# A change to a kernel

A Trainium2 kernel in raw Bass. Each change is traced through the code before it is run; then its result is given, and at the end why.

## The inputs

From the reference program:

~~~python
D_MODEL = 1024
BATCH = 1
SEQ = 512
DEPTH = 1
CHUNK = 64
Q_BLOCK = 128
ROPE_THETA = 500000.0
EPS = 1e-6
NEG = -1e30
MLA_HEADS = 8
MLA_Q_LORA = 384
MLA_KV_LORA = 256
MLA_NOPE = 64
MLA_ROPE = 32
MLA_V = 64
DSA_HEADS = 8
DSA_HEAD_DIM = 64
DSA_ROT = DSA_HEAD_DIM // 4
IDX_HEADS = 8
IDX_DIM = 64
IDX_ROT = IDX_DIM // 4
DSA_TOPK_MAX = 256
N_GROUPS = 8
EXPERTS_PER_GROUP = 4
N_EXPERTS = N_GROUPS * EXPERTS_PER_GROUP
EXPERT_FF = 256
TOPK_IN_GROUP = 2
IN_SIZES = (
    MLA_Q_LORA,
    MLA_KV_LORA,
    MLA_ROPE,
    DSA_HEADS * DSA_HEAD_DIM,
    DSA_HEADS * DSA_HEAD_DIM,
    DSA_HEADS * DSA_HEAD_DIM,
    IDX_HEADS * IDX_DIM,
    IDX_DIM,
    IDX_HEADS,
    D_MODEL,
    D_MODEL,
)
IN_WIDTH = sum(IN_SIZES)
DEPTH_2 = 2
HEAD_DIM = 128
ROT_DIM = HEAD_DIM // 4
DIL_PAIRS = ((128, 1), (512, 4), (2048, 16))
N_GROUPS_2 = len(DIL_PAIRS)
A_HEADS = D_MODEL // HEAD_DIM
A_WIDTH = A_HEADS * HEAD_DIM
A_QKV = N_GROUPS_2 * A_WIDTH
B_KEY = 128
B_VAL = 128
def setup_inputs(seed=0):
    out = dict(first_inputs(seed))
    for name, value in second_inputs(seed + 1).items():
        if name != "x":
            out[name + "_2"] = value
    return out
def setup_inputs(seed=0):
    import zlib
    import numpy as np
    out = dict(_drawn_inputs(seed))
    spreads = {}
    factors = {'mla_q_norm_g': 3.529,
     'mla_kv_norm_g': 2.89,
     'b_router_group': 4.009,
     'b_router_expert': 4.466,
     'q_gain_a_2': 8.0,
     'k_gain_a_2': 8.0,
     'mem_norm_gain_2': 8.0,
     'mem_q_gain_2': 8.0,
     'mem_k_gain_2': 8.0,
     'o_gain_b_2': 8.0}
    for name, (base, spread) in spreads.items():
        noise = np.random.default_rng([zlib.crc32(name.encode()), seed]).standard_normal(out[name].shape)
        drawn = base * np.exp(spread * noise) if base else spread * noise
        out[name] = __import__('jax').numpy.asarray(drawn.astype(out[name].dtype))
    for name, factor in factors.items():
        out[name] = (out[name] * factor).astype(out[name].dtype)
    return out
~~~

## The kernel

This version passes the check below. Parts that the changes do not touch are left out, as marked.

~~~python
from contextlib import ExitStack
import numpy as np
import concourse.bass as bass
from concourse import mybir
F32 = mybir.dt.float32
F32R = mybir.dt.float32r
I32 = mybir.dt.int32
ALU = mybir.AluOpType
ACT = mybir.ActivationFunctionType
AX = mybir.AxisListType
P = 128
T, D = 512, 1024
NT, KD = T // P, D // P
# ... lines 14 to 21 left out
TOPK = min(256, T // 4)
# ... lines 23 to 26 left out
MH = 4
HD = 128
C_CQ, C_CKV, C_KR, C_QB, C_KB, C_VB, C_QI, C_KI, C_WI, C_GA, C_GB = np.cumsum(
    [0, 384, 256, 32, 512, 512, 512, 512, 64, 8, 1024]).tolist()
def shape_constants():
    parts, at, n = [], {}, 0
    def add(name, a):
        nonlocal n
        a = np.ascontiguousarray(a, np.float32).reshape(P, -1)
        at[name] = (n, a.shape[1])
        parts.append(a)
        n += a.shape[1]
    p = np.arange(P)
    add("ident", np.eye(P))
    chunk_mask = np.where((p[None, :] // 64) <= (p[:, None] // 64), 0.0, NEG)
    add("cmask", np.concatenate([np.zeros((P, 384)), chunk_mask], 1))
    pos = (np.arange(NT)[None, :] * P + p[:, None]).astype(np.float32)
    for name, rot in (("A", 32), ("B", 16)):
        half = rot // 2
        inv = np.float32(THETA) ** (-np.arange(half, dtype=np.float32) * np.float32(2.0) / np.float32(rot))
        ang = pos[:, :, None] * inv.astype(np.float32)[None, None, :]
# ... lines 48 to 53 stand in the diff
    add("iota_s", np.broadcast_to(np.arange(P), (P, P)))
    add("empty", 513 + p[:, None])
    add("tok1", pos + 1)
    add("mod4", p[:, None] % 4 == p[None, 0:4])
    add("by4", np.concatenate([np.zeros((P, 96)), p[:, None] // 4 == p[None, 0:32], np.zeros((P, 96))], 1))
    moe_end = n
    dp = 4 * (p[:, None] - p[None, :])
    add("wmask", np.stack([np.where((dp + d >= 0) & (dp + d <= 128), 0.0, NEG)
                           for d in (3, 2, 1, 0, -1, -2, -3)], 1))
    add("dmask", np.stack([np.where(p[None, :] <= p[:, None], 0.0, NEG),
                           np.where((p[None, :] <= p[:, None]) & ((p[:, None] - p[None, :]) % 4 == 0), 0.0, NEG)], 1))
    inv2 = np.float32(THETA) ** (-np.arange(0, 32, 2, dtype=np.float32) / np.float32(32))
    add("inv2", np.broadcast_to(inv2, (P, 16)))
# ... lines 67 to 72 left out
    add("lmask", np.stack(levels, 1))
    sg = np.ones(T)
    sg[::64] = 0.0
    add("seg", np.broadcast_to(sg, (P, T)))
    return np.concatenate(parts, 1), at, (base_end, moe_end, dil_end, n)
CONST, CAT, (C_BASE, C_MOE, C_DIL, C_ALL) = shape_constants()
def build(nc, A, out):
    ctx = ExitStack()
    with ctx:
# ... lines 82 to 91 left out
        AT_hi = sb("AT_hi", [P, 12, T], F32R)
        AT_lo = sb("AT_lo", [P, 12, T], F32R)
# ... lines 94 to 98 left out
        pb = ctx.enter_context(nc.psum_tensor("pb", [P, 8, 512], F32))
        ACC = [pb[:, i, :] for i in range(4)]
        TP = [pb[:, 4 + i, :] for i in range(2)]
        SC = [pb[:, 6 + i, :] for i in range(2)]
        x_mid = nc.dram_tensor("x_mid", (T, D), F32, kind="Internal").ap()
        x_all = nc.dram_tensor("x_all", (T, D), F32, kind="Internal").ap()
        x_moe = nc.dram_tensor("x_moe", (T + P, D), F32, kind="Internal").ap()
        x_mid2 = nc.dram_tensor("x_mid2", (T, D), F32, kind="Internal").ap()
        top = [0]
        marks = {}
        def take(n, *shape, **kw):
# ... lines 110 to 112 left out
            return view(a, n, *shape)
        def view(a, n, *shape):
            v = arena[:, a:a + n]
            if len(shape) <= 1:
                return v
            names = "abcd"[:len(shape)]
            return v.rearrange("p (" + " ".join(names) + ") -> p " + " ".join(names),
                               **{k: m for k, m in zip(names, shape)})
        stat_at = [0]
        def stat(n):
            a = stat_at[0]
            stat_at[0] += n
            assert stat_at[0] <= 720
            return small[:, a:a + n]
        base0 = take(C_BASE)
        def const(name, where, first):
            a, n = CAT[name]
            return where[:, a - first:a - first + n]
# ... lines 131 to 136 stand in the diff
        g_moe = gains[:, 61:69]
        g_fin = gains[:, 53:61]
        g_mix, g_cq, g_ckv, g_ffn = gains[:, 0:8], gains[:, 8:11], gains[:, 11:13], gains[:, 13:21]
        g_n2 = [gains[:, 21:29], gains[:, 29:37]]
        g_mem = [gains[:, 37:45], gains[:, 45:53]]
        AT_mem_hi, AT_mem_lo = (a[:, 8:12, :].rearrange("p a b -> p (a b)").rearrange("p (k m) -> p k m", k=KD)
                                for a in (AT_hi, AT_lo))
        phase0 = top[0]
        pieces = []
        chunks = []
        CH = {}
        def chunk(name, srcs, n, at, k, per, nt=NT, mem=False, order=None, bank=0):
# ... lines 149 to 158 left out
            chunks.append(dict(first=first, count=k // per, n=n, at=at, per=per, nt=nt, mem=mem, bank=bank))
# ... lines 160 to 250 left out
        TPU, ntp = {}, [0]
        def tpu(name, n):
            TPU[name] = ntp[0]
            ntp[0] += n
        for name, n in (("n1", 8), ("cq", 3), ("ckv", 2), ("qa", 8), ("ka", 8), ("mla", 32), ("oa", 4),
                        ("qi", 4), ("ki", 1), ("qkb", 8), ("dsa", 32), ("ob", 4), ("y", 8), ("mem0", 8), ("h2", 8)):
# ... lines 257 to 294 left out
        tp_ready = S("tp_ready")
# ... lines 296 to 301 left out
        cqkv = view(phase0, 2688, NT, 672)
        top[0] = phase0 + 4096
        qk_tok = take(3072, NT, H8, 96)
        qaT = take(4096, H8, T)
        kaT = take(4096, H8, T)
# ... lines 307 to 309 left out
        att_pt = [work[:, 2048:2560], work[:, 2560:3072]]
        o_tok = qk_tok.rearrange("p a b c -> p (a b c)")[:, 0:2048].rearrange("p (t c) -> p t c", t=NT)
        ropetmp = work[:, 0:2048]
        a0 = phase0
        k_tok = view(a0, 2048, NT, 512)
        kidup = view(a0 + 2048, 512, NT, P)
        idx0 = view(a0 + 2688, 1024, NT, 256)
        v_tok = view(a0 + 4096, 2048, NT, 512)
        score = view(a0 + 6144, 1536, 3, 512)
        q_tok = view(a0 + 20480, 2048, NT, 512)
        idx1 = view(a0 + 22528, 1312, NT, 328)
        rope_b = [view(a0 + 23840 + 256 * t, 256) for t in range(3)] + [view(a0 + 3712, 256)]
# ... lines 322 to 328 stand in the diff
        gb = [view(a0 + 12576, 2048, NT, 512),
              view(a0 + 8480, 2048, NT, 512)]
        x1 = view(a0, 4096, NT, D)
        work2 = view(y_pos + 4096, 3072)
        assert y_pos + 4096 + 3072 <= n_arena
        s_sb2 = [work2[:, 512 * i:512 * i + 512] for i in range(2)]
        pt2 = [work2[:, 2048:2560], work2[:, 2560:3072]]
        rel = [work2[:, 0:512], work2[:, 512:1024]]
        tk = work2[:, 1024:1536]
        wi_s = stat(32).rearrange("p (t h) -> p t h", t=NT)
        max8 = stat(8)
        def norm_cols(n):
            return dict(ss=stat(n), ms=stat(n), rt=stat(n), rs=stat(n))
# ... lines 342 to 347 left out
        fin_ss, n2_ss, both_inv, both_rs, n2_rs, fin_tmp = stat(4), stat(4), stat(8), stat(8), stat(4), stat(4)
        sqrt_ready = stat(1)
        rs_perm = stat(4)
        rs_mod4 = stat(16).rearrange("p (t r) -> p t r", t=NT)
        far_at = stat_at[0]
        qk_n = norm_cols(12)
        q_rs = [stat(12).rearrange("p (t g) -> p t g", t=NT) for _ in range(2)]
        k_rs = stat(12).rearrange("p (t g) -> p t g", t=NT)
        gl_n = norm_cols(32)
        att_mx, att_nm, att_l, att_rl = stat(12), stat(4), stat(4), stat(4)
        LAST = [SC[0], SC[1], ACC[2], ACC[3]]
        w_slot = lambda buf, p, i: buf[:, i, 0:slot_cols(p)]
# ... lines 360 to 374 stand in the diff
        c_moe = take(C_MOE - C_BASE)
        before, iota_g, iota_s, empty, tok1, mod4, by4 = (const(k, c_moe, C_BASE) for k in ("before", "iota_g", "iota_s", "empty", "tok1",
                                                                                            "mod4", "by4"))
        h2T = take(4096, KD, T)
        gen_d = view(top[0], 2048, 2, D)
        gen_d_end = top[0] + 2048
        w_rt = take(KD * 40, KD, 40)
        b_rt = take(40)
        lg = take(NT * 40, NT, 40)
        rt = take(840)
        rankhot = take(NT * P, NT, P)
# ... lines 386 to 396 left out
        y_last = view(top[0], 1024)
# ... lines 398 to 404 left out
        def route(*shape):
            n = int(np.prod(shape))
# ... lines 407 to 410 left out
            return a if len(shape) == 1 else a.rearrange("p (" + " ".join(names) + ") -> p " + " ".join(names),
                                                         **dict(zip(names, shape)))
# ... lines 413 to 417 left out
        put = take(T)
        gen_at = top[0]
        gen_sil = take(1024, 2, T)
        gen_hid = take(1024, 2, T)
# ... lines 422 to 433 left out
        mem_at = a0 + 19712
        assert mem_at >= moe_top
        assert mem_at + 2304 + 2048 <= n_arena
        held = [view(at + 1024 * i, 1024) for at, n in ((mem_at + 2304, 2), (gen_at, 2), (big_at + 2048, 2)) for i in range(n)]
        memx = [view(mem_at, 2048, 2, D), take(2048, 2, D)]
        junkD = view(top[0], 1024)
        km_tok = [view(mem_at, 1024, 2, 512), take(1024, 2, 512)]
        vm = [view(mem_at + 1024, 1024, 2, 512), take(1024, 2, 512)]
        kmT = take(1024, MH, MEM)
        qm_tok = take(2048, NT, 512)
        qmT = take(2048, MH, T)
        mg = [view(mem_at + 2048, 256), take(256)]
# ... lines 446 to 455 left out
        c_dil = view(dil_at, C_DIL - C_MOE)
        wmask, dmask, inv2 = (const(k, c_dil, C_MOE) for k in ("wmask", "dmask", "inv2"))
        qkg = view(n_arena - 896, 768, 3, 2, P)
        cos2 = view(n_arena - 128, 64, NT, 16)
        sin2 = view(n_arena - 64, 64, NT, 16)
        rot = view(dil_at - 260, 260)
        top[0] = l2_0 + (C_DIL - C_MOE) + 896
        qT = take(3072, 2, 3, T)
        kT = take(3072, 2, 3, T)
# ... lines 465 to 475 left out
        n3x = view(phase0, 4096, NT, D)
        res2 = view(l2_0 + (C_DIL - C_MOE) + 896, 4096, NT, D)
# ... lines 478 to 480 left out
        lmask, seg = (const(k, c_gla, C_DIL) for k in ("lmask", "seg"))
# ... lines 482 to 491 left out
        lq = take(2048, 4, T)
        lk = take(2048, 4, T)
        lf = take(2048, 4, T)
        lv = take(2048, NT, 512)
        G64 = take(2048, 4, T)
        kq = [take(T) for _ in range(5)]
        res3 = view(at_lq + 2048, 4096, NT, D)
# ... lines 499 to 508 left out
        lAs = [view(lA_at, 2048, NT, T), lA]
        diags = [view(at, 2560, NT, 640)[:, :, 0:P] for at in (lA_at, at_ltok)]
# ... lines 511 to 515 left out
        def dil_unit(hd, r):
# ... lines 517 to 519 left out
            return dict(s=[(DS[0], q(0), kT[:, b, 0, :], wmask[:, (3 - r) * P:(7 - r) * P], sc(0)),
# ... lines 521 to 524 left out
        DS = [SC[0], SC[1][:, 0:P], SC[1][:, P:2 * P]]
        D_OUT = SC[1][:, 2 * P:3 * P]
# ... lines 527 to 546 left out
        def mem_pair(l, i):
            h, q = i // 2, 2 * (i % 2)
            return dict(q=[qmT[:, h, P * t:P * t + P] for t in (q, q + 1)], k=kmT[:, h, :],
                        scale=ns[f"qm{l}"]["rs"].rearrange("p (q h) -> p h q", h=MH)[:, h, q:q + 2],
# ... lines 551 to 569 left out
        def _(sp):
            for t in range(NT):
                sp.dma_start(xr[:, t, :], A["x"][0, t * P:t * P + P, :]).then_inc(S(f"x_in{t}"), 16)
            def load(p):
# ... lines 574 to 577 left out
                dst = raw_slot(p).rearrange("p (k n) -> p k n", k=per)
                share = 96 // len(loads)
                for c0, w, src in loads:
                    sp.dma_start(dst[:, :, c0:c0 + w], src).then_inc(raw_loaded(p)[0], share)
# ... lines 582 to 597 left out
        def wait_tp_read(eng, name, n):
            for par in range(2):
                last = max(u for u in range(TPU[name], TPU[name] + n) if u % 2 == par) if n > 1 or TPU[name] % 2 == par else None
# ... lines 601 to 614 left out
        def _(pool):
            chain = [0]
            def link(ins):
                chain[0] += 1
                ins.then_inc(S("pool_step"), 1)
                pool.wait_ge(S("pool_step"), chain[0])
            def rope(x1, x2, cos, sin, tmp, shape):
                n = int(np.prod(shape))
                v = [tmp[:, i * n:i * n + n].rearrange("p (t h c) -> p t h c", t=shape[0], h=shape[1]) for i in range(4)]
                bc = lambda a: a.unsqueeze(2).broadcast_to([P] + list(shape))
                c, s = bc(cos), bc(sin)
                pool.tensor_tensor(v[0], x1, c, ALU.mult)
                pool.tensor_tensor(v[1], x2, s, ALU.mult)
                pool.tensor_tensor(v[2], x2, c, ALU.mult)
                link(pool.tensor_tensor(v[3], x1, s, ALU.mult))
                pool.tensor_tensor(x1, v[0], v[1], ALU.subtract)
                return pool.tensor_tensor(x2, v[2], v[3], ALU.add)
# ... lines 632 to 637 stand in the diff
                for i, w in enumerate(("mem_q_gain_2", "mem_k_gain_2")):
                    pool.dma_start(mg[l][:, P * i:P * i + P], A[w][l:l + 1, :].broadcast_to([P, P])).then_inc(S(f"memx{l}"), 16)
            for t in range(NT):
                wait_read(pool, "cqkv1", t)
            kr = cqkv[:, :, 640:672].unsqueeze(2)
            rope(kr[:, :, :, 0:16], kr[:, :, :, 16:32], ropeA[0], ropeA[1], ropetmp[:, 1024:1280], (NT, 1, 16)
                 ).then_inc(S("kr_rot"), 1)
            for i in range(2):
                for t in range(NT):
                    wait_read(pool, f"uq{i}", t)
                q = qk_tok[:, :, 4 * i:4 * i + 4, :]
# ... lines 649 to 676 left out
            pool.dma_start(c_moe, A["const"][:, C_BASE:C_MOE]).then_inc(S("moe_in"), 16)
# ... lines 678 to 684 left out
            for i in range(2):
# ... lines 686 to 689 left out
                pool.dma_start(rows_of(x_moe[0:T])[:, :, half], x1[:, :, half]).then_inc(S("x_moe_in"), 16)
# ... lines 691 to 711 left out
            pool.dma_start(c_dil, A["const"][:, C_MOE:C_DIL]).then_inc(S("dil_in"), 16)
# ... lines 713 to 718 left out
            with pool.If(pool.value_load(flag[0:1, 0:1], min_val=0, max_val=T) > 0):
# ... lines 720 to 744 left out
            pool.dma_start(c_gla, A["const"][:, C_DIL:C_ALL]).then_inc(S("gla_in"), 16)
# ... lines 746 to 770 left out
        def _(act):
            his = [0]
            def feed(p):
# ... lines 774 to 778 left out
                act.activation(w_slot(whi, p, p % SPL), raw_slot(p), ACT.Copy).then_inc(hi_done, 1)
# ... lines 780 to 784 left out
            def evac(name, dst, func=ACT.Copy, scale=1.0, fed=False, rows=None, row_scale=None):
# ... lines 786 to 788 left out
                for t in range(chunks[j]["nt"]):
# ... lines 790 to 792 left out
                    d = dst(t)
# ... lines 794 to 797 left out
                    act.activation(d, src, func, scale=scale if row_scale is None else row_scale[:, t:t + 1]).then_inc(acc_free[bank], 1)
                if not fed:
                    after(j)
            def hi(name, i, dst, src, gain=None):
                act.wait_ge(tp_ready, TPU[name] + i + 1)
                act.activation(dst, src, ACT.Copy, scale=1.0 if gain is None else gain).then_inc(act_hi, 1)
            def tcopy(name, i, dst, src, scale=1.0):
                u = TPU[name] + i
                act.wait_ge(tp_ready, u + 1)
                act.activation(dst, src, ACT.Copy, scale=scale).then_inc(tp_free[u % 2], 1)
            def tb(name, i):
                return TP[(TPU[name] + i) % 2]
# ... lines 810 to 816 left out
            def memory_heads(l, tiles):
                U0 = AU[f"mat{l}"]
                def exponentials(i):
# ... lines 820 to 823 left out
                    for s, x in enumerate(pair(SC[U % 2])):
                        e = act.activation(pair(u["sb"])[s], x, ACT.Exp, bias=pair_nm[U % 2][:, s:s + 1], scale=u["scale"][:, s:s + 1],
                                           accum_out=pair_l[U % 2][:, s:s + 1])
                    e.then_inc(att_p, 1)
                def out_of_psum(i):
                    u, U, tu = mem_pair(l, i), U0 + i, TPU[f"mat{l}"] + i
                    act.wait_ge(att_o, U + 1)
                    act.wait_ge(att_r, U + 1)
                    for s in range(2):
                        o = act.activation(u["o"][s], TP[tu % 2][:, P * s:P * s + P], ACT.Copy, scale=pair_rl[U % 3][:, s:s + 1])
# ... lines 834 to 844 left out
            def attention_beside(name, unit, n, tiles, kept):
                U0 = AU[name]
                def out_of_psum(i):
                    u, U, tu = unit(i), U0 + i, TPU[name] + i
                    act.wait_ge(att_o, U + 1)
                    act.wait_ge(att_r, U + 1)
                    act.activation(u["o"], TP[tu % 2][:, 0:u["dv"]], ACT.Copy, scale=att_rl[:, U % 4:U % 4 + 1]
                                   ).then_inc(tp_free[tu % 2], 1)
                for i in range(n + 1):
                    if i < n:
                        u, U = unit(i), U0 + i
                        act.wait_ge(att_m, U + 1)
                        s = u["sb"][U % len(u["sb"])][:, 0:u["kw"]]
                        act.activation(s, s, ACT.Exp, bias=att_nm[:, U % 4:U % 4 + 1],
                                       accum_out=att_l[:, U % 4:U % 4 + 1]).then_inc(att_p, 1)
                    for ended, dst, at in kept:
                        if i in at:
                            t = at.index(i)
                            wait_acc(act, CH[ended], t)
                            act.activation(dst[:, t, :], ACC[t], ACT.Copy, scale=n1_rs[:, t:t + 1]).then_inc(acc_free[t], 1)
# ... lines 865 to 869 left out
            def head_norm(name, chunk, tok, nt, dst, sq):
# ... lines 871 to 875 left out
                root(name, dst)
# ... lines 877 to 882 left out
            def memory_hi(l, ks=range(KD)):
                for k in ks:
                    hi(f"mem{l}", k, AT_mem_hi[:, k, :], tb(f"mem{l}", k)[:, 0:MEM], g_mem[l][:, k:k + 1])
            def memory_stage(l):
                name = f"n{l + 2}"
                j = CH[f"mkv{l}1"]
                if l:
                    for k in range(KD):
                        hi(name, k, AT_hi[:, k, :], tb(name, k), g_n2[l][:, k:k + 1])
# ... lines 892 to 899 left out
                for t in range(NT):
                    wait_acc(act, j, t)
                    act.activation(qm_tok[:, t, :], ACC[t], ACT.Copy, scale=1.0 if l else rs_perm[:, t:t + 1]).then_inc(acc_free[t], 1)
                    for h in ((), (0,), (1,), (2, 3))[t]:
                        tcopy(f"km{l}", h, kmT[:, h, :], tb(f"km{l}", h)[:, 0:MEM])
# ... lines 905 to 908 left out
                for h in range(MH):
                    tcopy(f"qm{l}", h, qmT[:, h, :], tb(f"qm{l}", h))
                memory_heads(l, BESIDE_MEM[l])
            def gate_out(l, c, tmp):
                j = CH[f"gate{l}{THIRDS[l][c]}"]
                for t in range(NT):
# ... lines 915 to 918 left out
                    act.activation(tmp[n % len(tmp)], ACC[t][:, :], ACT.Silu, scale=rs_perm[:, t:t + 1]).then_inc(acc_free[t], 1)
            def gate_tanh(c, t):
# ... lines 921 to 923 left out
                act.activation(gate_tmp[c][t], ACC[t], ACT.Tanh, scale=0.5).then_inc(S("tanh"), 1)
            def gated_hi(l, c, ks=range(4)):
                if c == 1:
                    wait_used(act, f"gate{l}{THIRDS[l][2]}")
                for k in ks:
                    hi(f"y{l}{c}", k, AT_hi[:, (8 + 4 * c + k) % 12, :], tb(f"y{l}{c}", k))
            act.dma_start(base0, A["const"][:, 0:C_BASE]).then_inc(S("consts"), 16)
# ... lines 931 to 941 left out
            act.activation(gains[:, 0:61], SC[0][:, 0:61], ACT.Copy).then_inc(S("gains_ready"), 1)
            act.wait_ge(S("gains_ready"), 1)
            for k in range(KD):
                hi("n1", k, AT_hi[:, k, :], tb("n1", k), g_mix[:, k:k + 1])
# ... lines 946 to 961 left out
            for k in range(3):
                hi("cq", k, AT_hi[:, 8 + k, :], tb("cq", k), g_cq[:, k:k + 1])
# ... lines 964 to 974 left out
            for k in range(2):
                hi("ckv", k, AT_hi[:, 8 + k, :], tb("ckv", k), g_ckv[:, k:k + 1])
            evac("idx1", lambda t: idx1[:, t, :], rows="n1")
            evac("uv", lambda t: v_a[:, t, :], rows="ckv")
            for h in range(H8):
                tcopy("qa", h, qaT[0:96, h, :], tb("qa", h)[0:96, :])
            evac("uk", lambda t: qk_tok[:, t, :, 0:64], rows="ckv")
            for h in range(H8):
                tcopy("ka", h, kaT[0:96, h, :], tb("ka", h)[0:96, :])
                if h % 4 == 3:
                    feed(chunks[CH["qkvb0"]]["first"] + h // 4 + SPL)
            attention_beside("mla", mla_unit, 32, BESIDE_MLA,
                             (("qkvb0", q_tok, (8, 9, 10, 11)), ("qkvb1", k_tok, (28, 29, 31, 32))))
            j = CH["qkvb2"]
            for k in range(4):
                hi("oa", k, AT_hi[:, 8 + k, :], tb("oa", k))
            feed(chunks[j]["first"] + SPL)
# ... lines 992 to 1000 stand in the diff
                    wait_acc(act, j, i - 2)
                    act.activation(v_tok[:, i - 2, :], ACC[i - 2], ACT.Copy, scale=n1_rs[:, i - 2:i - 1]).then_inc(acc_free[i - 2], 1)
            after(j)
            for n in range(24):
                kw = P * (n // 8 + 2)
                act.wait_ge(S("idx_mm"), n + 1)
                if n >= 2:
                    act.wait_ge(S("idx_add"), n - 1)
                act.activation(rel[n % 2][:, 0:kw], SC[n % 2][:, 0:kw], ACT.Relu, scale=0.125).then_inc(S("idx_relu"), 1)
                if n:
                    nm, q, t = BESIDE_INDEX[n - 1]
                    if nm == "ga0" and q == 3:
                        wait_acc(act, CH["ga0"], t)
                        act.activation(y1[:, t, 0:512], ACC[t], ACT.Sigmoid, scale=n1_rs[:, t:t + 1]).then_inc(acc_free[t], 1)
# ... lines 1015 to 1018 left out
            for t in range(NT):
                wait_acc(act, j, t)
                act.activation(y1[:, t, 512:1024], ACC[t], ACT.Sigmoid, scale=n1_rs[:, t:t + 1]).then_inc(acc_free[t], 1)
# ... lines 1022 to 1027 left out
            for k in range(4):
                hi("ob", k, AT_hi[:, 8 + k, :], tb("ob", k))
                wait_acc(act, CH["gb1"], k)
                act.activation(gb[1][:, k, :], ACC[k], ACT.Copy, scale=n1_rs[:, k:k + 1]).then_inc(acc_free[k], 1)
# ... lines 1032 to 1039 left out
            for k in range(4):
                hi("y", k, AT_hi[:, k, :], tb("y", k))
            after(CH["ob1"])
            j = CH["out0"]
            for k in range(4, KD):
                hi("y", k, AT_hi[:, k, :], tb("y", k))
# ... lines 1046 to 1061 left out
            for k in range(4):
                tcopy("h2", k, h2T[:, k, :], tb("h2", k), g_ffn[:, k:k + 1])
# ... lines 1064 to 1066 left out
            for k in (4, 6):
                tcopy("h2", k, h2T[:, k, :], tb("h2", k), g_ffn[:, k:k + 1])
# ... lines 1069 to 1078 left out
            def gathered(g, i):
                act.wait_ge(tp_ready, TPU["moe"] + 2 * g + i + 1)
                for k in range(4):
                    r = act.activation(xg_hi[g % 2][:, 4 * i + k, :], tb("moe", 2 * g + i)[:, k * P:k * P + P], ACT.Copy,
                                       scale=g_moe[:, 4 * i + k:4 * i + k + 1])
                r.then_inc(act_hi, 1)
            def silu(n):
# ... lines 1086 to 1090 left out
                act.activation(sg_sb[n % 2], ACC[n % 2][:, 0:FF], ACT.Silu, scale=slot_rs[:, n // EPG:n // EPG + 1]).then_inc(S("silu"), 1)
            def hidden_hi(n):
                act.wait_ge(S("hd_t"), n + 1)
                act.activation(hd_hi[n % 2], SC[n % 2][:, 0:FF], ACT.Copy).then_inc(S("hd_hi"), 1)
# ... lines 1095 to 1097 left out
            for n in range(NEXP):
# ... lines 1099 to 1103 left out
                if n == NEXP - 2:
                    tcopy("put", 0, put, tb("put", 0))
# ... lines 1106 to 1117 left out
            act.activation(y_last[:, 0:512], ACC[2], ACT.Copy).then_inc(S("y_last"), 1)
            feeds("dn", NEXP - 1, (1,))
            act.wait_ge(S("flag_in"), 1)
            with act.If(act.value_load(flag[0:1, 0:1], min_val=0, max_val=T) > 0):
                for k in range(KD):
                    act.wait_ge(S("gen_t"), k + 1)
                    act.activation(h2T[:, k, :], TP[k % 2], ACT.Copy, scale=g_ffn[:, k:k + 1]).then_inc(S("gen_h"), 1)
# ... lines 1125 to 1141 left out
            for k in range(KD):
                hi("n2", k, AT_hi[:, k, :], tb("n2", k), g_n2[0][:, k:k + 1])
# ... lines 1144 to 1147 left out
                if k == 5:
                    for t in range(2):
                        wait_acc(act, j, t)
                        act.activation(vm[0][:, t, :], ACC[t], ACT.Copy).then_inc(acc_free[t], 1)
# ... lines 1152 to 1159 left out
            for hd in range(9):
                for i in range(12):
                    step, r = attention_step(i)
                    if hd:
# ... lines 1164 to 1169 left out
                        elif step == "output":
                            act.wait_ge(att_o, U + 1)
                            act.wait_ge(att_r, U + 1)
                            act.activation(u["o"], D_OUT, ACT.Copy, scale=att_rl[:, U % 4:U % 4 + 1]).then_inc(att_done, 1)
# ... lines 1174 to 1185 left out
                    if q == 3:
                        for t in range(NT):
                            wait_acc(act, j, t)
                            if nm == "v":
                                act.activation(v2[:, hd % 2, t, :], ACC[t][:, 0:384], ACT.Copy, scale=rs_perm[:, t:t + 1]).then_inc(acc_free[t], 1)
                            else:
                                if t >= 2 or n:
                                    act.wait_ge(S("qk_red"), NT * n + t - 1)
                                act.activation(sqs[t % 2], ACC[t][:, 0:384], ACT.Square, scale=rs_perm[:, t:t + 1]).then_inc(S("qk_sq"), 1)
                    name, dst = (f"dq_{hd}", qT) if i == 6 else (f"dk_{hd}", kT)
                    if i in (6, 10):
                        for g in (0, 1):
                            tcopy(name, g, dst[:, hd % 2, g, :], tb(name, g))
# ... lines 1199 to 1203 left out
                    if i in (6, 10):
                        tcopy(name, 2, dst[:, hd % 2, 2, :], tb(name, 2))
# ... lines 1206 to 1228 left out
            act.activation(lb1, lbl[:, 1, :], ACT.Sigmoid, scale=-1.0).then_inc(S("lb_ready"), 1)
# ... lines 1230 to 1237 left out
            for hh in range(2):
# ... lines 1239 to 1245 left out
                for i in range(4):
                    u = TPU[f"fl{hh}"] + i
                    act.wait_ge(tp_ready, u + 1)
                    act.activation(lf[:, i, :], TP[u % 2], ACT.Sigmoid)
                    act.activation(lk[:, i, :], TP[u % 2], ACT.Sigmoid, scale=-1.0).then_inc(tp_free[u % 2], 1)
# ... lines 1251 to 1257 left out
                for i in range(4):
                    tcopy(f"ql{hh}", i, lq[:, i, :], tb(f"ql{hh}", i))
# ... lines 1260 to 1272 left out
                def head_out(H):
                    act.wait_ge(S("gl_o"), H + 1)
                    act.activation(mix[:, :, P * H:P * H + P], TP[H % 2].rearrange("p (t c) -> p t c", t=NT),
                                   ACT.Copy).then_inc(S("gl_od"), 1)
# ... lines 1277 to 1313 left out
        def _(dve):
            chain, los = [0], [0]
            def link(ins):
                chain[0] += 1
                ins.then_inc(S("dve_step"), 1)
                dve.wait_ge(S("dve_step"), chain[0])
# ... lines 1320 to 1333 left out
            def lo(name, i, dst, src, hi, gain=None):
                u = TPU[name] + i
                los[0] += 1
                dve.wait_ge(act_hi, los[0])
                if gain is None:
                    r = dve.tensor_tensor(dst, src, hi.bitcast(F32), ALU.subtract)
                else:
                    r = dve.scalar_tensor_tensor(dst, src, gain, hi.bitcast(F32), ALU.mult, ALU.subtract)
                r.then_inc(tp_free[u % 2], 1)
            def tb(name, i):
                return TP[(TPU[name] + i) % 2]
# ... lines 1345 to 1354 left out
            def row_norm(name, nt, width, rows, dst=None):
                dve.wait_ge(norm_ss, so_far(name, 1, nt))
                mean(name, ns[name], width)
                for t in range(nt):
                    dve.tensor_scalar((dst or rows)(t), rows(t), ns[name]["rs"][:, t:t + 1], None, ALU.mult
# ... lines 1360 to 1384 left out
            def memory_heads(l, tiles):
                U0 = AU[f"mat{l}"]
                def maxima(i):
                    u, U = mem_pair(l, i), U0 + i
                    dve.wait_ge(att_s, U + 1)
                    link(dve.tensor_reduce(pair_mx[U % 2], SC[U % 2].rearrange("p (u k) -> p u k", u=2), AX.X, ALU.max))
                    dve.scalar_tensor_tensor(pair_nm[U % 2], pair_mx[U % 2], -1.0, u["scale"], ALU.mult, ALU.mult).then_inc(att_m, 1)
                maxima(0)
                maxima(1)
                for i in range(8):
                    u, U, tu = mem_pair(l, i), U0 + i, TPU[f"mat{l}"] + i
# ... lines 1396 to 1399 left out
                    dve.wait_ge(tp_ready, tu + 1)
# ... lines 1401 to 1407 left out
            def attention_beside(name, unit, n, tiles, between):
                U0 = AU[name]
                def maxima(i):
                    u, U = unit(i), U0 + i
                    r, kw = U % 4, u["kw"]
                    nm, mx = att_nm[:, r:r + 1], att_mx[:, 3 * r:3 * r + 1]
                    dve.wait_ge(att_s, U + 1)
                    link(dve.tensor_tensor_reduce(u["sb"][U % len(u["sb"])][:, 0:kw], SC[U % 2][:, 0:kw], u["mask"], u["scale"],
# ... lines 1416 to 1418 left out
                for i in range(n):
                    u, U, tu = unit(i), U0 + i, TPU[name] + i
# ... lines 1421 to 1425 left out
                    dve.wait_ge(tp_ready, tu + 1)
                    dve.tensor_copy(pt[:, 0:u["kw"]], TP[tu % 2][:, 0:u["kw"]]).then_inc(att_c, 1)
# ... lines 1428 to 1434 left out
            def accumulate(name, dst, fed=0):
                j = CH[name]
                during(j, fed)
                for t in range(NT):
                    wait_acc(dve, j, t)
                    d = dst(t)
# ... lines 1441 to 1444 left out
            def memory_lo(l, ks=range(KD)):
                for k in ks:
                    lo(f"mem{l}", k, AT_mem_lo[:, k, :], tb(f"mem{l}", k)[:, 0:MEM], AT_mem_hi[:, k, :], g_mem[l][:, k:k + 1])
            def memory_stage(l):
                name = f"n{l + 2}"
                j = CH[f"mkv{l}1"]
                for k in range(KD) if l else ():
                    lo(name, k, AT_lo[:, k, :], tb(name, k), AT_hi[:, k, :], g_n2[l][:, k:k + 1])
# ... lines 1453 to 1477 left out
            def gated_lo(l, c, ks=range(4)):
                for k in ks:
                    r = (8 + 4 * c + k) % 12
                    lo(f"y{l}{c}", k, AT_lo[:, r, :], tb(f"y{l}{c}", k), AT_hi[:, r, :])
# ... lines 1482 to 1486 left out
            for k in range(KD):
                lo("n1", k, AT_lo[:, k, :], tb("n1", k), AT_hi[:, k, :], g_mix[:, k:k + 1])
# ... lines 1489 to 1494 left out
            for k in range(3):
                lo("cq", k, AT_lo[:, 8 + k, :], tb("cq", k), AT_hi[:, 8 + k, :], g_cq[:, k:k + 1])
# ... lines 1497 to 1504 left out
            for k in range(2):
                lo("ckv", k, AT_lo[:, 8 + k, :], tb("ckv", k), AT_hi[:, 8 + k, :], g_ckv[:, k:k + 1])
# ... lines 1507 to 1517 left out
            for k in range(4):
                lo("oa", k, AT_lo[:, 8 + k, :], tb("oa", k), AT_hi[:, 8 + k, :])
            flow("qkvb2")
            ROUNDS = TOPK // 8
            def top_rounds(first, count):
                for n in range(first, first + count):
                    qt, r = 1 + n // ROUNDS, n % ROUNDS
                    kw = P * (qt + 1)
                    sc, left = score[:, qt - 1, 0:kw], tk[:, 0:kw]
# ... lines 1527 to 1533 left out
            for n in range(24):
                qt, h = 1 + n // 8, n % 8
                kw = P * (qt + 1)
                sc, w = score[:, qt - 1, 0:kw], wi_s[:, qt, h:h + 1]
                dve.wait_ge(S("idx_relu"), n + 1)
                if h == 0:
                    dve.tensor_scalar(sc, rel[n % 2][:, 0:kw], w, None, ALU.mult).then_inc(S("idx_add"), 1)
                else:
                    dve.wait_ge(S("idx_add"), n)
                    dve.scalar_tensor_tensor(sc, rel[n % 2][:, 0:kw], w, sc, ALU.mult, ALU.add).then_inc(S("idx_add"), 1)
                if h == 7:
                    dve.wait_ge(S("idx_add"), n + 1)
                    link(dve.tensor_tensor(sc[:, kw - P:kw], sc[:, kw - P:kw], cmask[:, 384:512], ALU.add))
# ... lines 1547 to 1570 left out
            for k in range(4):
                lo("ob", k, AT_lo[:, 8 + k, :], tb("ob", k), AT_hi[:, 8 + k, :])
            def y_lo(ks):
                for k in ks:
                    lo("y", k, AT_lo[:, k, :], tb("y", k), AT_hi[:, k, :])
# ... lines 1576 to 1610 left out
            def h2_evac(k):
                u = TPU["h2"] + k
                dve.wait_ge(tp_ready, u + 1)
                dve.tensor_scalar(h2T[:, k, :], TP[u % 2], g_ffn[:, k:k + 1], None, ALU.mult).then_inc(tp_free[u % 2], 1)
            def gathered(g, i):
                u = TPU["moe"] + 2 * g + i
# ... lines 1617 to 1633 left out
            rt = SC[0][:, 0:NT * 40].rearrange("p (t c) -> p t c", t=NT)
# ... lines 1635 to 1650 left out
            link(dve.tensor_tensor(r_eq, SC[1][:, 0:NT * 8].rearrange("p (t c) -> p t c", t=NT), oneh, ALU.mult))
# ... lines 1652 to 1706 left out
            def hidden_lo(n):
                dve.wait_ge(S("hd_hi"), n + 1)
                dve.tensor_tensor(hd_lo[n % 2], SC[n % 2][:, 0:FF], hd_hi[n % 2].bitcast(F32), ALU.subtract
# ... lines 1710 to 1744 left out
            with dve.If(dve.value_load(flag[0:1, 0:1], min_val=0, max_val=T) > 0):
# ... lines 1746 to 1749 left out
                with dve.Fori(0, NGRP * EPG) as e:
# ... lines 1751 to 1753 left out
                    for i in range(2 * NT):
# ... lines 1755 to 1757 left out
                        dve.scalar_tensor_tensor(x, SC[i % 2], comb32[:, t, bass.ds(e, 1)], x, ALU.mult, ALU.add
# ... lines 1759 to 1773 left out
            for k in range(KD):
                lo("n2", k, AT_lo[:, k, :], tb("n2", k), AT_hi[:, k, :], g_n2[0][:, k:k + 1])
# ... lines 1776 to 1794 left out
            C3 = 2 * np.pi - C1 - C2
# ... lines 1796 to 1798 left out
            link(dve.tensor_scalar(rot_k, rot_a, 1 / (2 * np.pi), ROUND, ALU.mult, ALU.add))
# ... lines 1800 to 1804 left out
            dve.tensor_scalar(rot_c, rot_c, float(np.pi / 2), None, ALU.add).then_inc(S("rot_ang"), 1)
            dve.wait_ge(S("rs_mm"), 1)
            dve.tensor_copy(rs_perm, SC[0][:, 0:4]).then_inc(S("rs_perm"), 1)
            memory_stage(0)
            end_phase(dve, "DVE")
            def dil_probs(hd, r):
# ... lines 1811 to 1814 left out
                for k, w in ((0, 4 * P), (1, 2 * P)):
                    tu = TPU[f"da{r}_{hd - 1}"] + k
                    dve.wait_ge(tp_ready, tu + 1)
# ... lines 1818 to 1820 left out
            for hd in range(9):
                for i in range(12):
                    step, r = attention_step(i)
                    if hd:
# ... lines 1825 to 1828 left out
                        if step == "scores":
                            dve.wait_ge(att_s, U + 1)
                            at = 0
                            for g, (src, _, keys, mask, scale) in enumerate(u["s"]):
                                w = keys.shape[1]
                                ins = dve.tensor_tensor_reduce(d_s[:, at:at + w], src[:, 0:w], mask, scale, LOW,
# ... lines 1835 to 1853 left out
                    if q == 3 and nm != "v":
                        if n:
                            dve.wait_ge(tp_ready, TPU[f"dq_{hd}" if nm == "k" else f"dk_{hd - 1}"] + 3)
# ... lines 1857 to 1890 left out
            row_norm("n3", NT, D, lambda t: res2[:, t, :], dst=lambda t: n3x[:, t, :])
# ... lines 1892 to 1915 left out
            for hh in range(2):
# ... lines 1917 to 1952 left out
                def exponents(n):
# ... lines 1954 to 1958 left out
                    if half <= 64:
                        ref = halves(G64[:, h, :], half)[0][:, :, half - 1:half].broadcast_to([P, T // (2 * half), half])
# ... lines 1961 to 1963 left out
                    else:
                        by_seg = lambda a: a.rearrange("p n (j c) -> p n j c", c=64)
                        for d, src, f in ((d1, keys, far[half // 64 - 2]), (d2, late, far[half // 64 - 1])):
                            off = f[:, h, :].rearrange("p (n j) -> p n j", n=T // (2 * half)).unsqueeze(3)
                            off = off.broadcast_to([P, T // (2 * half), half // 64, 64])
                            r = dve.tensor_tensor(by_seg(d), by_seg(src), off, ALU.add)
                    r.then_inc(S("gl_e"), 1)
                def collect(m):
# ... lines 1972 to 1974 left out
                    src = four(SC[m % 2])
                    if m:
                        dve.wait_ge(S("gl_c"), m)
                    if i == 0:
                        mask = lmask[:, 7, :].bitcast(I32).unsqueeze(1).broadcast_to([P, NT, P])
                        dve.copy_predicated(diag, mask, src).then_inc(S("gl_c"), 1)
                    elif i <= 7:
                        half = 1 << i - 1
                        mask = halves(lmask[:, i - 1, :], half)[1].bitcast(I32).unsqueeze(1).broadcast_to([P, NT, 64 // half, half])
                        dve.copy_predicated(diag.rearrange("p t (n s c) -> p t n s c", s=2, c=half)[:, :, :, 1, :], mask,
                                            SC[m % 2][:, 0:256].rearrange("p (t n c) -> p t n c", t=NT, c=half)
# ... lines 1986 to 1989 left out
                    else:
                        dve.tensor_copy(lA[:, 0:2, 2 * P:4 * P], SC[m % 2].rearrange("p (s t) -> p s t", s=2)
# ... lines 1992 to 2044 left out
        def _(pe):
# ... lines 2046 to 2072 left out
            def project(name, operand=None):
                c = chunks[CH[name]]
                if isinstance(operand, str):
                    operand = range(TPU[operand], TPU[operand] + c["count"] * c["per"])
# ... lines 2077 to 2081 left out
            def transposes(name, i, blocks, place=None):
                u = TPU[name] + i
# ... lines 2084 to 2092 left out
                tr.then_inc(tp_ready, 1)
# ... lines 2094 to 2098 left out
            def memory_heads(l, tiles):
                name = f"mat{l}"
                U0 = AU[name]
                def scores(i):
# ... lines 2103 to 2105 left out
                    for q, dst in zip(u["q"], pair(SC[U % 2])):
                        mm = pe.matmul(dst, q, u["k"], start=True, stop=True)
# ... lines 2108 to 2112 left out
                def output(i):
                    u, U, tu = mem_pair(l, i), U0 + i, TPU[name] + i
# ... lines 2115 to 2131 left out
            def attention_beside(name, unit, n, tiles):
                U0 = AU[name]
                def scores(i):
# ... lines 2135 to 2137 left out
                    pe.matmul(SC[U % 2][:, 0:u["kw"]], u["q"], u["k"], start=True, stop=True).then_inc(att_s, 1)
                def probs_t(i):
# ... lines 2140 to 2142 left out
                    transposes(name, i, [s[:, P * b:P * b + P] for b in range(u["kw"] // P)])
                def output(i):
                    u, U, tu = unit(i), U0 + i, TPU[name] + i
                    pe.wait_ge(att_c, U + 1)
                    pt, nb = u["pt"][i % len(u["pt"])], u["kw"] // P
# ... lines 2148 to 2212 left out
            def ready(name, units):
                for k in units:
                    u = TPU[name] + k
# ... lines 2216 to 2222 left out
            pe.transpose(SC[0][:, 0:61], gain_rows[0:61, :], ident[0:61, 0:61]).then_inc(S("gains_t"), 1)
# ... lines 2224 to 2266 left out
            for s in range(17):
# ... lines 2268 to 2275 left out
                elif s < 9:
# ... lines 2277 to 2279 left out
                    if i < 4:
                        half = (idx0, idx1)[i // 2]
                        transposes("qi", i, [half[:, t, P * (i % 2):P * (i % 2) + P] for t in range(NT)])
                    else:
                        transposes("ki", 0, [kidup[:, t, :] for t in range(NT)])
                else:
                    i = s - 9
                    if i % 4 == 0:
                        pe.wait_ge(S("b_rot"), 2 + i // 4)
                    transposes("qkb", i, [(q_tok, k_tok)[i // 4][:, t, P * (i % 4):P * (i % 4) + P] for t in range(NT)])
            wait_tp_read(pe, "qi", 4)
# ... lines 2291 to 2301 stand in the diff
                project_tile(*tile)
            for name in ("oa0", "oa1"):
                project(name)
            pe.wait_ge(S("idx_relu"), 24)
            wait_tp_read(pe, "qkb", 8)
            attention_beside("dsa", dsa_unit, 32, BESIDE_DSA)
            wait_tp_read(pe, "dsa", 32)
            for k in range(4):
                transposes("ob", k, [o_tokb[:, t, P * k:P * k + P] for t in range(NT)])
            project("ob0", "ob")
            def y_t(k):
                pe.wait_ge(S("y_sum"), NT * (k // 4) + NT)
                transposes("y", k, [y1[:, t, P * k:P * k + P] for t in range(NT)])
            def y_ready(i):
                for u in (TPU["y"] + 2 * i, TPU["y"] + 2 * i + 1):
# ... lines 2317 to 2333 left out
            def route(ks):
                for k in ks:
                    u = TPU["h2"] + k
                    pe.wait_ge(tp_free[u % 2], u // 2 + 1)
                    for t in range(NT):
                        mm = pe.matmul(SC[0][:, 40 * t:40 * t + 40], h2T[:, k, t * P:t * P + P], w_rt[:, k, :],
# ... lines 2340 to 2363 left out
            pe.matmul(SC[1][:, 0:8 * NT], before, oneh, start=True, stop=False)
            for b in range(NT - 1):
                later = NT - 1 - b
                mm = pe.matmul(SC[1][:, 8 * (b + 1):8 * NT].rearrange("p (t c) -> p t c", t=later), ones,
# ... lines 2368 to 2384 left out
            def gate_up(n, qs):
                g, e = n // EPG, n % EPG
                for q in qs:
# ... lines 2388 to 2392 left out
                    if e == 0 and q % 2 == 0:
                        u = TPU["moe"] + 2 * g + q // 2
# ... lines 2395 to 2402 left out
            def hidden_t(n):
                pe.wait_ge(S("hid_done"), n + 1)
                for b in range(2):
                    tr = pe.transpose(SC[n % 2][:, b * P:b * P + P], hid_sb[n % 2][:, b * P:b * P + P], ident)
# ... lines 2407 to 2449 left out
            with pe.If(pe.value_load(flag[0:1, 0:1], min_val=0, max_val=T) > 0):
# ... lines 2451 to 2459 left out
                with pe.Fori(0, NGRP * EPG) as e:
# ... lines 2461 to 2468 left out
                    for i in range(2 * NT):
                        t, n = i // 2, i % 2
                        pe.wait_ge(S("gen_add"), e * 8 + (i + 1))
                        for f in range(2):
                            mm = pe.matmul(SC[i % 2], gen_hid[:, f, t * P:t * P + P], gen_d[:, f, 512 * n:512 * n + 512],
# ... lines 2474 to 2497 left out
            for i in range(4):
# ... lines 2499 to 2505 left out
                if i == 1:
                    pe.wait_ge(S("rs_mod4"), 1)
                    for t in range(NT):
                        mm = pe.matmul(SC[0][:, 0:4], by4[:, 96 - 32 * t:224 - 32 * t], rs_mod4[:, t, :], start=t == 0, stop=t == NT - 1)
# ... lines 2510 to 2512 left out
            for hd in range(9):
                for i in range(12):
                    step, r = attention_step(i)
                    if hd:
                        u = dil_unit(hd - 1, r)
                        U, name = u["U"], f"da{r}_{hd - 1}"
                        if step == "scores":
# ... lines 2520 to 2523 left out
                            for dst, q, k, _, _ in u["s"]:
                                mm = pe.matmul(dst[:, 0:k.shape[1]], q, k, start=True, stop=True)
# ... lines 2526 to 2570 left out
            for hh in range(2):
# ... lines 2572 to 2588 left out
                for h in range(4):
                    H = 4 * hh + h
                    for i in range(10):
# ... lines 2592 to 2610 left out
                        for c0, s, rhs in blocks:
                            dst = SC[m % 2][:, c0:c0 + int(np.prod(rhs.shape[1:]))]
                            if len(rhs.shape) == 3:
                                dst = dst.rearrange("p (n c) -> p n c", c=rhs.shape[2])
                            mm = pe.matmul(dst, tile(k, s), rhs, start=True, stop=True)
# ... lines 2616 to 2645 left out
def kernel(x, norm_mix_g, w_in, mla_q_norm_g, w_uq, mla_kv_norm_g, w_uk, w_uv, w_o_a, w_o_b, w_out,
# ... lines 2647 to 2652 left out
    arrays = dict(
# ... lines 2654 to 2661 left out
    arrays = {name: np.ascontiguousarray(a) for name, a in arrays.items()}
    arrays["const"] = CONST
# ... lines 2664 to 2666 left out
    out = nc.dram_tensor("out", (1, T, D), F32, kind="ExternalOutput").ap()
    build(nc, aps, out)
    return run_bass_kernel_spmd(nc, [arrays], core_ids=[0]).results[0]["out"]
~~~

## The check

Each version is built for the chip and then run in the instruction-level simulator with its race detector on. The run must end, and the outputs must be finite and agree with the reference within bounds. A version can fail by a data race, a semaphore race, a deadlock, NaN or inf, wrong values, a read of memory that it has not written, or a refusal by the build. The simulator fills memory that was never written with NaN and refuses most reads of bytes that still belong to an earlier tile. The race detector takes semaphore waits and drains, with what follows from them, as order. Queue order serves between TensorE's matmuls and transposes, except in the row-tile case below; on another engine it does not order a compute instruction's write after an earlier compute instruction's read, whatever the distance. It also counts as data races, when nothing orders them, two engines on one PSUM bank and 32-partition quadrant, reads included; two matmuls from different row tiles of one tiling mode into one bank and quadrant; and two Pool instructions in which different Q7 cores both read or both write the same 16 partitions, the cores being counted from each operand's start partition. A wait on an engine's compute instruction covers its earlier compute instructions. Most reads of SBUF or PSUM bytes last written under another tensor's name are refused, padding included.

## Change 1, to the kernel above

~~~diff
--- before.py
+++ after.py
@@ -48,6 +48,7 @@
         add("cos" + name, np.cos(ang))
         add("sin" + name, np.sin(ang))
     add("ones", np.ones((P, P)))
+    add("upper", np.stack([p < 64, p >= 64], 1))
     base_end = n
     add("before", (p[:, None] < p[None, :]).astype(np.float32))
     add("iota_g", np.broadcast_to(np.arange(8), (P, 8)))
@@ -131,6 +132,7 @@
         ident = const("ident", base0, 0)
         cmask = const("cmask", base0, 0)
         ones = const("ones", base0, 0)
+        upper = const("upper", base0, 0)
         ropeA = [const(k + "A", base0, 0).rearrange("p (t c) -> p t c", t=NT) for k in ("cos", "sin")]
         ropeB = [const(k + "B", base0, 0).rearrange("p (t c) -> p t c", t=NT) for k in ("cos", "sin")]
         gains = take(72)
@@ -322,7 +324,8 @@
         gain_rows = work[:, 2048:2176]
         qkbT = view(a0 + 8480, 4096, 8, T)
         qiT = view(a0 + 12576, 2048, 4, T)
-        kiT = view(a0 + 14624, 512)
+        kiT = [view(a0 + 14624, 512), view(a0 + 7680, 512)]
+        kbT = [qkbT[:, 4:8, :], view(a0 + 22528, 2048, 4, T)]
         o_tokb = k_tok
         y_pos = a0 + 8480 + 4096 + 2048 + 512
         y1 = view(y_pos, 4096, NT, D)
@@ -360,15 +363,14 @@
         def mla_unit(i):
             h, qt = i // NT, i % NT
             kw = P * (qt + 1)
-            return dict(q=qaT[0:96, h, qt * P:qt * P + P], k=kaT[0:96, h, 0:kw], mask=cmask[:, 512 - kw:512], scale=96 ** -0.5,
+            return dict(q=qaT[:, h, qt * P:qt * P + P], k=kaT[:, h, 0:kw], mask=cmask[:, 512 - kw:512], scale=96 ** -0.5,
                         kw=kw, v=[v_a[:, b, 64 * h:64 * h + 64] for b in range(qt + 1)],
                         dv=64, o=o_tok[:, qt, 64 * h:64 * h + 64], sb=att_s_sb, pt=att_pt)
         def dsa_unit(i):
             h, qt = i % H8, i // H8
             kw = P * (qt + 1)
-            r0 = 64 * (h % 2)
             mask = cmask[:, 384:512] if qt == 0 else score[:, qt - 1, 0:kw]
-            return dict(q=qkbT[r0:r0 + 64, h // 2, qt * P:qt * P + P], k=qkbT[r0:r0 + 64, 4 + h // 2, 0:kw], mask=mask, scale=0.125,
+            return dict(q=qkbT[:, h // 2, qt * P:qt * P + P], k=kbT[h % 2][:, h // 2, 0:kw], mask=mask, scale=0.125,
                         kw=kw, v=[v_tok[:, b, 64 * h:64 * h + 64] for b in range(qt + 1)],
                         dv=64, o=o_tokb[:, qt, 64 * h:64 * h + 64], sb=s_sb2, pt=pt2)
         top[0] = a0 + 4096
@@ -632,6 +634,8 @@
             with nc.allow_non_contiguous_dma(reason="gains as columns"):
                 pool.dma_start(g_moe.rearrange("p (q j) -> p q j", j=2),
                                A["norm_ffn_g"][0].rearrange("(q p j) -> p q j", p=P, j=2)).then_inc(S("g_moe_in"), 16)
+            for a in (qaT, kaT):
+                pool.memset(a[96:P], 0.0)
             pool.wait_ge(S("consts"), 16)
             def load_memory(l):
                 pool.dma_start(memx[l], A["mem_2"][0].rearrange("(t p) d -> p t d", p=P)).then_inc(S(f"memx{l}"), 16)
@@ -992,9 +996,16 @@
             for i in range(4):
                 tcopy("qi", i, qiT[:, i, :], tb("qi", i))
             feed(chunks[j]["first"] + 1 + SPL)
-            tcopy("ki", 0, kiT, tb("ki", 0))
+            def key_pair(name, i, dst):
+                act.wait_ge(tp_ready, TPU[name] + i + 1)
+                act.activation(dst[0], tb(name, i), ACT.Copy, scale=upper[:, 0:1])
+                tcopy(name, i, dst[1], tb(name, i), upper[:, 1:2])
+            key_pair("ki", 0, kiT)
             for i in range(8):
-                tcopy("qkb", i, qkbT[:, i, :], tb("qkb", i))
+                if i < 4:
+                    tcopy("qkb", i, qkbT[:, i, :], tb("qkb", i))
+                else:
+                    key_pair("qkb", i, [a[:, i - 4, :] for a in kbT])
                 if i == 2:
                     feed(chunks[j]["first"] + 2 + SPL)
                 if 2 <= i < 2 + NT:
@@ -2291,11 +2302,10 @@
             wait_tp_read(pe, "ki", 1)
             for n in range(24):
                 qt, h = 1 + n // 8, n % 8
-                r0 = 64 * (h % 2)
                 kw = P * (qt + 1)
                 if n >= 2:
                     pe.wait_ge(S("idx_relu"), n - 1)
-                pe.matmul(SC[n % 2][:, 0:kw], qiT[r0:r0 + 64, h // 2, qt * P:qt * P + P], kiT[r0:r0 + 64, 0:kw],
+                pe.matmul(SC[n % 2][:, 0:kw], qiT[:, h // 2, qt * P:qt * P + P], kiT[h % 2][:, 0:kw],
                           start=True, stop=True).then_inc(S("idx_mm"), 1)
                 project_tile(*BESIDE_INDEX[n])
             for tile in GA[27:]:
~~~

### Trace

1. The diff, hunk by hunk.
- Constants: a new `upper` [128, 2] (column 0 is p < 64, column 1 is p ≥ 64) before `base_end`. `C_BASE`, `base0` and `phase0` grow by 2 floats.
- `upper = const("upper", base0, 0)`.
- `kiT` becomes two views, at a0+14624 and a0+7680 (512 each). `kbT` is `qkbT[:, 4:8, :]` plus a view at a0+22528 of 2048.
- `mla_unit`: q and k take all 128 partitions of `qaT` and `kaT`, where they took 0:96.
- `dsa_unit`: q takes 128 partitions, and k comes from `kbT[h % 2]`.
- Pool: `pool.memset(a[96:P], 0.0)` for `qaT` and `kaT`, with no `then_inc` and no wait.
- Act: `key_pair` reads one TP bank twice with scales `upper[:, 0:1]` and `upper[:, 1:2]`. Only the second read increments `tp_free`.
- PE index loop: 128-partition `qiT` against `kiT[h % 2]` into `SC[n % 2]`.

2. Space. The new views hang on `a0 = phase0`, which moves by 2 floats (8 bytes). The asserts against `n_arena` involve `y_pos + 4096 + 3072` = a0+22304 and `mem_at + 4352` = a0+24064, while the last `rope_b` of the three ends at a0+24608. The value of `n_arena` is left out, so no total can be formed. Offsets stay multiples of 4 bytes, the fp32 element size.

3. Placement of the new views, as offsets from a0.
- `cqkv` 0..2688, `qk_tok` 4096..7168, `qaT` 7168..11264, `kaT` 11264..15360.
- `score` 6144..7680, `qkbT` 8480..12576, `qiT` 12576..14624, `kiT[0]` 14624..15136.
- `kiT[1]` 7680..8192 lies in the gap between `score` and `qkbT` and inside the old `qaT`. Can Act write it while an MLA score matmul still reads `qaT`? The write follows `act.wait_ge(tp_ready, TPU["ki"] + 1)`. That increment comes from a PE transpose issued after the MLA matmuls, and a wait on an engine's compute instruction covers its earlier compute instructions. That wait orders the two.
- `kbT[1]` 22528..24576 covers `idx1` (22528..23840) and most of `rope_b[0..2]` (23840..24608), and it starts where `q_tok` ends.

4. Is `kbT[1]` written while `idx1` or `rope_b` is still live? The first write is `key_pair("qkb", 4, ...)`, with destination `kbT[1][:, 0, :]` = 22528..23040, after `tp_ready ≥ TPU["qkb"] + 5`. PE's `qi` transposes 2 and 3 read `idx1` earlier in PE order, so the wait covers them. For i = 4, PE waits `b_rot ≥ 2 + 4 // 4 = 3`, so the Pool rope steps up to the third increment are complete before that transpose. The last trip, i = 7, writes 24064..24576, also behind `b_rot ≥ 3`. `wi_s` is derived from the index weights, the last 8 columns of `idx1` (256 + 64 + 8 = 328); the lines that read them are left out, so that order cannot be settled from the printed code.

5. Arithmetic. For DSA with h = 0, `kbT[0][:, 0]` holds the transpose of heads 0 and 1 times `upper[:, 0]`, so rows 64..127 are zero and the 128-row contraction equals the old r0 = 0 one. For h = 7, `kbT[1][:, 3]` keeps rows 64..127, which is head 7 in `qkbT[:, 3]`. For the index loop, `kidup` is the duplicated 64-wide key, and n = 0 (h = 0), n = 11 (h = 3) and n = 23 (h = 7) choose `kiT[0]`, `kiT[1]`, `kiT[1]`, matching the old r0 = 0, 64, 64. For MLA, rows 96..127 contribute 0·0 once the memsets have landed. The values agree.

6. Counts and operands in `key_pair`. Each unit still gives one `tp_free` increment, from the trailing `tcopy`, which covers the earlier activation on the same engine. Both reads of the PSUM bank are on ScalarE, so no second engine is added on it. An fp32 [128, 1] SBUF pointer is a legal scale. Act sees `upper` through `consts`: its `gains` copy reads `SC[0]` after a PE transpose that uses `ident` from the same DMA. PE's `wait_tp_read(pe, "ki", 1)` and `wait_tp_read(pe, "qkb", 8)` cover both halves of each pair.

7. The Pool memsets: legality and neighbours. The targets are SBUF, partitions 96..127, 4096 floats each. `qaT[96:P]` and `kaT[96:P]` are two consecutive Pool writes with the same start partition, so counted from the start partition, cores 0 and 1 write the same 16-partition groups in both instructions. No different cores meet between these two.

8. The memsets against the next Pool compute instructions. These are the four `rope` multiplies into `ropetmp[:, 1024:1280]` on partitions 0..127, where cores 6 and 7 write partitions 96..127. The memsets write those partitions with cores 0 and 1. The check counts as a race two Pool instructions in which different Q7 cores both write the same 16 partitions, with cores counted from each operand's start partition. Is there an order between them? Between the memsets and the first `pool.tensor_tensor(v[0], ...)` stand `pool.wait_ge(S("consts"), 16)` and `wait_read(pool, "cqkv1", t)`. These wait on a DMA and on other engines. The memsets carry no increment, so no other engine can have waited on them. The Trainium skill, GPSIMD Engine Reference, states that consecutive Pool instructions are not a barrier between the Q7 cores and, for an instruction that reads partitions a different core wrote in the preceding one, that a wait on the producer's completion semaphore is needed. The first such wait is `link(pool.tensor_tensor(v[3], ...))`, which comes after four full-width writes have been issued. The printed lines leave the memsets unordered against `v[0]`..`v[3]`, on every schedule.

9. The memsets against PE's reads. PE reads `qaT` and `kaT` rows 96..127 in the MLA scores. `kr_rot` and the later rope increments are Pool instructions after the memsets, so a wait on them covers the memsets. The `ka` transposes need the rotated `kr`, and the scores follow the Act copies of `ka`. This chain closes, and the rows are written before their first read, so neither NaN nor an unwritten read arises there.

10. The memsets against earlier users of 7168..15360. The memsets run at the start with no wait. `cqkv` ends at 2688 and 4096 floats are reserved below `qk_tok`. Whether `xr`, `work` or `gain_rows` alias this range is in lines left out. Act's `qa` and `ka` copies write partitions 0:96, which are disjoint bytes.

11. Weighing. Values, semaphore counts and the PE-side orders hold in the printed code. The fault met first is step 8: the memsets start at partition 96, the rope multiplies start at partition 0, different cores write partitions 96..127, and no wait on a Pool completion lies between them. It does not depend on schedule. The overlap of `kbT[1]` with `idx1` and `rope_b` is a second, only possible race. The forecast is a data race reported on Pool at the first `rope`.

Verdict before the run: it fails with a data race (chance of passing: 30 in 100).

### Result

The version failed with a data race.

~~~text
RaceCondition: Serialization hazard (Pool instruction with Q7 core 0 writing SBUF partitions 96-111 then Pool instruction with Q7 core 6 writing SBUF partitions 96-111): the earlier instruction is Pool instruction #7 and engine Pool is only synchronized with Pool instructions through #4 when the current instruction issues; two Q7 cores both reading, or both writing, the same 16 SBUF partitions at the same time can corrupt data and hang the Pool engine (seen on trn2 hardware). Make the Pool engine wait for the earlier instruction's completion before it issues the current one.
Earlier instruction:
I-1274 :  PL Memset out=[dt.float32@arena_set+2489866:[[25808, 32], [1, 4096]]] mode=Const constant=0 
Current instruction:
I-1280 :  PL TensorTensor wait:S[acc_free3]>=2 out=[dt.float32@arena_set+19466:[[25808, 128], [1, 64]]] in=[dt.float32@arena_set+1674:[[25808, 128], [672, 4], [1, 16]], dt.float32@arena_set+640:[[25808, 128], [1, 64]]] op=AluOpType.mult 
~~~

## Trying a fix

Step 8 found it: instruction #7, I-1274, is the `kaT` memset (core 0), and I-1280 is `v[0]` (core 6), on partitions 96-111; Pool is synchronized only through #4. The `qaT` memset has the same slip. Both need completion waits; `link` supplies them.

~~~diff
--- before.py
+++ after.py
@@ -636,5 +636,5 @@
                                A["norm_ffn_g"][0].rearrange("(q p j) -> p q j", p=P, j=2)).then_inc(S("g_moe_in"), 16)
             for a in (qaT, kaT):
-                pool.memset(a[96:P], 0.0)
+                link(pool.memset(a[96:P], 0.0))
             pool.wait_ge(S("consts"), 16)
             def load_memory(l):
~~~

Each memset now raises `pool_step` and Pool waits for that count, so both have landed before `v[0]` issues. `chain` counts them too, so later `link` waits stay consistent unless a left-out line waits on a fixed `pool_step` count. The wait depends only on an earlier Pool instruction, so it cannot deadlock. The main risk is the reuse of `idx1` and `rope_b` by `kbT[1]`, which the first race may have hidden; passing is still likelier. Chance of passing: 77 in 100.

The patched version passed the check.

The run confirms that the waits in `link` order the memsets before the rope multiplies; the patched version was not run on a chip. This cures the fault. "Both need completion waits" is false: the wait on the second memset covers the first as well, so the wait between the memsets is more order than needed.

## Why change 1 failed

The two writes share no bytes. The check's rule decides: cores are counted from each operand's start partition, so disjoint bytes are no defence. Queue order does not serve on Pool, and the wait that the multiply carries, on `acc_free3`, covers neither memset: they carry no increment, so no other engine can have waited on them. The multiply also stands in the original kernel, where no printed Pool write starting at partition 96 preceded it. The message says that such a pair can corrupt data and hang Pool, as seen on trn2.

The trace in hindsight. Step 8 decided it, with the right pair, cores and missing wait.

The addresses settle part of step 10: `ropetmp[:, 1024:1280]` is at 19466 and the `kr` read at 1674 gives `phase0` = 1674 − 640 = 1034. So `work` starts at 19466 − 1024 = 18442, which is a0+17408, and `work` and `gain_rows` lie above `kaT`. The row length 25808 exceeds a0+24608 = 25642 of step 2.

Steps 4, 6 and 9 rested in part on left-out lines: the `b_rot` increments, PE's wait on `consts`, and the waits of the `ka` transposes. The second suspicion, `kbT[1]` over `idx1` and `rope_b`, stands unchanged in the patched version, where the detector reported no race.

To carry over. When a change adds or moves a Pool compute instruction, count the Q7 cores from each operand's start partition, for it and for the Pool instructions before and after it, even on disjoint bytes. Where different cores would both read or both write the same 16 partitions, check that Pool waits for the completion of the earlier instruction, or of a Pool compute instruction after it, or drains, before it issues the later one.
